# A change to a kernel

A Trainium2 kernel in Tile. Each change is traced through the code before it is run; then its result is given, and at the end why.

## The inputs

From the reference program:

~~~python
D_MODEL = 1024
BATCH = 1
SEQ = 256
DEPTH = 2
GRID_W = 64
MEM_LEN = 256
HEAD_DIM = 64
Q_BLOCK = 128
ROPE_THETA = 10000.0
LN_EPS = 1e-5
RMS_EPS = 1e-6
NA_HEADS = 4
NA_ROWS = 8
NA_COLS = 16
GQA_HEADS = 8
GQA_KV_HEADS = 2
GQA_GROUP = GQA_HEADS // GQA_KV_HEADS
MLA_HEADS = 4
MLA_Q_RANK = 256
MLA_KV_RANK = 128
MLA_NOPE = 64
MLA_ROPE = 32
MLA_V = 64
N_BRANCH = 3
A_WIDTH = NA_HEADS * HEAD_DIM
B_WIDTH = GQA_HEADS * HEAD_DIM
C_WIDTH = MLA_HEADS * MLA_V
IN_SPLITS = (A_WIDTH, A_WIDTH, A_WIDTH,
             B_WIDTH, GQA_KV_HEADS * HEAD_DIM, GQA_KV_HEADS * HEAD_DIM,
             MLA_Q_RANK, MLA_KV_RANK, MLA_ROPE,
             N_BRANCH * D_MODEL)
IN_COLS = sum(IN_SPLITS)
MEM_HEADS = 4
MEM_HEAD_DIM = D_MODEL // MEM_HEADS
D_FF = ((8 * D_MODEL // 3 + 127) // 128) * 128
N_EXPERTS = 8
TOP_K = 2
N_DENSE = (DEPTH + 1) // 2
N_MOE = DEPTH // 2
ALPHA = (2 * DEPTH) ** 0.25
BETA = (8 * DEPTH) ** -0.25
kernel_name = 'hybrid_natten_gqa_mla_moe_encoder'
~~~

The reference program's inputs, by name, type and shape:

~~~text
x: float32 [1, 256, 1024]
mem: float32 [1, 256, 1024]
emb_ln_g: float32 [1024]
emb_ln_b: float32 [1024]
w_in: float32 [2, 1024, 5024]
na_rpb: float32 [2, 4, 15, 31]
gqa_q_norm: float32 [2, 64]
gqa_k_norm: float32 [2, 64]
mla_q_norm: float32 [2, 256]
mla_kv_norm: float32 [2, 128]
mla_w_uq: float32 [2, 256, 384]
mla_w_ukv: float32 [2, 128, 512]
w_proj_a: float32 [2, 256, 1024]
w_proj_b: float32 [2, 512, 1024]
w_proj_c: float32 [2, 256, 1024]
w_out: float32 [2, 1024, 1024]
mem_wq: float32 [2, 1024, 1024]
mem_wkv: float32 [2, 1024, 2048]
mem_wo: float32 [2, 1024, 1024]
ln_g: float32 [2, 3, 1024]
ln_b: float32 [2, 3, 1024]
ffn_w_gu: float32 [1, 1024, 5632]
ffn_w_down: float32 [1, 2816, 1024]
moe_router: float32 [1, 1024, 8]
moe_w_gu: float32 [1, 8, 1024, 5632]
moe_w_down: float32 [1, 8, 2816, 1024]
~~~

## The kernel

This version passes the check below. Parts that the changes do not touch are left out, as marked.

~~~python
from contextlib import ExitStack
import numpy as np
import concourse.bass as bass
import concourse.tile as tile
from concourse import mybir
FT = mybir.dt.float32
FR = mybir.dt.float32r
BF = mybir.dt.bfloat16
I32 = mybir.dt.int32
U32 = mybir.dt.uint32
AF = mybir.ActivationFunctionType
OP = mybir.AluOpType
AX = mybir.AxisListType
PSUM = bass.MemoryType.PSUM
DEPTH, S, D, M = 2, 256, 1024, 256
GRID_W = 64
NA_ROWS, NA_COLS = 8, 16
DFF, E = 2816, 8
ALPHA = float((2 * DEPTH) ** 0.25)
LN_EPS, RMS_EPS = 1e-5, 1e-6
NEG = -1.0e30
CAP = 128
class Pack:
    def __init__(self, name, K, chunks, groups):
        self.name, self.K, self.chunks, self.groups = name, K, chunks, groups
        self.off, o = {}, 0
        for c, (c0, cn) in enumerate(chunks):
            for g, (k0, kn) in enumerate(groups):
                self.off[c, g] = o
                o += 128 * kn * cn
        self.size = o
    def host(self, w, out):
        w3 = w.reshape(self.K // 128, 128, w.shape[1])
        for c, (c0, cn) in enumerate(self.chunks):
            for g, (k0, kn) in enumerate(self.groups):
                o = self.off[c, g]
                out[o:o + 128 * kn * cn].reshape(128, kn, cn)[:] = \
                    w3[k0:k0 + kn, :, c0:c0 + cn].transpose(1, 0, 2)
def cut(a, b, n):
    return [(i, min(n, b - i)) for i in range(a, b, n)]
ALL = [(0, 8)]
P_IN = Pack("w_in", D, [(1536, 256), (1792, 160)] + cut(512, 1536, 256) + cut(0, 512, 256)
            + cut(1952, 5024, 256), ALL)
P_PROJ = Pack("w_proj", D, cut(0, 1024, 256), ALL)
P_OUT = Pack("w_out", D, cut(0, 1024, 256), ALL)
P_Q = Pack("mem_wq", D, cut(0, 1024, 256), ALL)
P_KV = Pack("mem_wkv", D, cut(0, 2048, 256), ALL)
P_O = Pack("mem_wo", D, cut(0, 1024, 256), ALL)
P_FU = Pack("ffn_gu", D, [x for j in range(0, DFF, 256) for x in ((j, 256), (DFF + j, 256))], ALL)
GUC = [x for j in range(6) for x in ((j * 512, min(512, DFF - j * 512)),
                                     (DFF + j * 512, min(512, DFF - j * 512)))]
P_GU = Pack("gu", D, GUC, cut(0, 8, 4))
P_DN = Pack("dn", DFF, cut(0, 1024, 512), cut(0, 22, 4))
MIX = [P_IN, P_PROJ, P_OUT, P_Q, P_KV, P_O]
def _rope(seq, rot):
    t = np.arange(seq)
    row = (t // GRID_W).astype(np.float32)
    col = (t % GRID_W).astype(np.float32)
    n = rot // 4
    inv = (10000.0 ** (-np.arange(n, dtype=np.float32) / np.float32(n))).astype(np.float32)
    ang = np.concatenate([row[:, None] * inv, col[:, None] * inv], axis=-1).astype(np.float32)
    c, s = np.cos(ang), np.sin(ang)
    cc = np.concatenate([c, c], 1).astype(np.float32)
    ss = np.concatenate([-s, s], 1).astype(np.float32)
    return np.ascontiguousarray(np.stack([cc, ss], 1).reshape(2, 128, 2, rot).transpose(1, 0, 2, 3))
def _bias(rpb):
    t = np.arange(S)
    r, c = t // GRID_W, t % GRID_W
    c0 = np.clip(c - NA_COLS // 2, 0, GRID_W - NA_COLS)
    inside = (c[None, :] >= c0[:, None]) & (c[None, :] < c0[:, None] + NA_COLS)
    dr = r[None, :] - r[:, None] + NA_ROWS - 1
    dc = np.clip(c[None, :] - c[:, None] + NA_COLS - 1, 0, 2 * NA_COLS - 2)
    out = np.full((DEPTH, 4, S, S), NEG, np.float32)
    out[:, :, inside] = rpb[:, :, dr[inside], dc[inside]]
    return np.ascontiguousarray(out.reshape(DEPTH, 4, 2, 128, S).transpose(0, 1, 3, 2, 4))
# ... lines 76 to 86 left out
        src = {"w_in": a["w_in"][l], "w_out": a["w_out"][l], "mem_wq": a["mem_wq"][l],
               "mem_wkv": a["mem_wkv"][l], "mem_wo": a["mem_wo"][l],
               "w_proj": np.concatenate([a["w_proj_a"][l], a["w_proj_c"][l], a["w_proj_b"][l]], 0)}
# ... lines 90 to 115 left out
def bcast(ap, off, n):
    return bass.AP(tensor=ap.tensor, offset=ap.offset + off, ap=[[0, 128], [1, n]])
def f32(ap):
    return ap.bitcast(FT)
class K:
    def __init__(self, ctx, tc, I, out):
        self.tc, self.nc, self.I, self.out = tc, tc.nc, I, out
        nc = self.nc
        P = lambda **kw: ctx.enter_context(tc.tile_pool(**kw))
        self.const = P(name="const", bufs=1)
        self.wp = P(name="wp", bufs=3)
        self.tp = P(name="tp", bufs=2)
        self.xp = P(name="xp", bufs=2)
        self.sm = P(name="sm", bufs=4)
        self.mm = P(name="mm", bufs=3, space=PSUM)
        self.ps = P(name="ps", bufs=2, space=PSUM)
        c = self.const
        self.idn = c.tile([128, 128], FT, name="idn")
        nc.sync.dma_start(self.idn, I["eye"])
        self.half = c.tile([128, 1], FT, name="half")
        nc.vector.memset(self.half, -0.5)
        self.raws, self.nraw = [self.wp], 0
        self.cuts = 4
        self.base = {}
        o = 0
# ... lines 141 to 144 left out
    def unit(self, src, base, pk, c, g):
        nc = self.nc
        cn, kn = pk.chunks[c][1], pk.groups[g][1]
        o = base + pk.off[c, g]
        n = kn * cn
        raw = self.raws[self.nraw % len(self.raws)].tile([128, n], FT, name="raw", tag="raw")
        self.nraw += 1
        nc.sync.dma_start(raw, bass.AP(tensor=src.tensor, offset=src.offset + o, ap=[[n, 128], [1, n]]))
        hi = self.wp.tile([128, kn, cn], FR, name="hi", tag="hi")
        lo = self.wp.tile([128, kn, cn], FR, name="lo", tag="lo")
# ... lines 155 to 161 left out
        return hi, lo
    def chunk(self, src, base, pk, c):
        return [(k0, kn, *self.unit(src, base, pk, c, g)) for g, (k0, kn) in enumerate(pk.groups)]
    def mix(self, pk, l, c):
        return self.chunk(self.I["wm"], self.base[pk.name, l], pk, c)
    def mm3(self, out, a, b, first, last, **kw):
        t = self.nc.tensor
        t.matmul(out, a[0], b[0], start=first, stop=False, **kw)
        t.matmul(out, a[0], b[1], start=False, stop=False, **kw)
        t.matmul(out, a[1], b[0], start=False, stop=last, **kw)
    def tm(self, ps, xT, units, t0, c0=0, cn=None, tn=128, K0=0, KT=8):
        for k0, kn, hi, lo in units:
            for k in range(kn):
                kk = k0 + k
                a = [x[:, kk, t0:t0 + tn] for x in xT]
                cols = slice(c0, hi.shape[2] if cn is None else c0 + cn)
                self.mm3(ps, a, (hi[:, k, cols], lo[:, k, cols]), kk == K0, kk == K0 + KT - 1)
    def fm(self, ps, xT, units, b, ks=range(8)):
        for k0, kn, hi, lo in units:
            for k in range(kn):
                kk = k0 + k
                if kk not in ks:
                    continue
                w = (hi[:, k, b * 128:(b + 1) * 128], lo[:, k, b * 128:(b + 1) * 128])
                self.mm3(ps, w, [x[:, kk, :] for x in xT], kk == ks[0], kk == ks[-1])
    def split(self, src, hi, lo, scale=None):
        nc = self.nc
        if scale is None:
            nc.scalar.activation(hi, src, AF.Copy)
            nc.vector.tensor_tensor(lo, src, f32(hi), op=OP.subtract)
        else:
            nc.scalar.activation(hi, src, AF.Copy, scale=scale)
            nc.vector.scalar_tensor_tensor(lo, src, scale, f32(hi), op0=OP.mult, op1=OP.subtract)
    def T8(self, name):
        return [self.tp.tile([128, 8, S], FR, name=name + s, tag="T" + s) for s in "hl"]
    def load_ln(self, i):
        gb = self.xp.tile([128, 2, D], FT, name="gb", tag="gb", bufs=1)
        self.nc.sync.dma_start(gb.rearrange("p a d -> p (a d)"), bcast(self.I["lnv"], i * 2 * D, 2 * D))
        return gb
    def rsqrt(self, out, v, n):
        self.nc.gpsimd.tensor_tensor(out, v, self.half.to_broadcast([128, n]), op=OP.pow)
    def stats(self, y, t, i):
        if t == i == 0:
            self.st = [self.sm.tile([128, 2, 6], FT, name="st") for _ in range(2)]
        self.nc.vector.bn_stats(self.st[t][:, i], y[:, t, i * 512:(i + 1) * 512])
    def ln(self, y, t, gb, out, then=None):
        nc = self.nc
        ag = self.sm.tile([128, 2], FT, name="ag")
        nc.vector.bn_aggr(ag, self.st[t])
        rs = self.sm.tile([128, 2], FT, name="rs")
# ... lines 212 to 221 left out
    def ln_all(self, y, i):
        nc = self.nc
        gb = self.load_ln(i)
        xT = self.T8("xT")
        for t in range(2):
            def transpose(j):
                p = self.ps.tile([128, 4, 128], FT, name="pt", tag="t")
                for b in range(4):
                    c = (4 * j + b) * 128
                    nc.tensor.transpose(p[:, b, :], y[:, t, c:c + 128], self.idn)
                self.split(p, *(z[:, 4 * j:4 * j + 4, t * 128:(t + 1) * 128] for z in xT))
            self.ln(y, t, gb, y, transpose)
        return xT
    def residual(self, units_of, xT, x):
        for i in range(2):
            u = [units_of(2 * i + c) for c in range(2)]
            for t in range(2):
                p = self.mm.tile([128, 2, 256], FT, name="pm", tag="mm")
                for c in range(2):
                    self.tm(p[:, c], xT, u[c], t * 128)
                self.add(x, t, i, p)
    def add(self, x, t, i, p):
        a = x[:, t, i * 512:i * 512 + 512]
        self.nc.vector.scalar_tensor_tensor(a, a, ALPHA, p, op0=OP.mult, op1=OP.add)
        self.stats(x, t, i)
    def fm_unit(self, xT, u):
        p = self.mm.tile([128, 2, S], FT, name="pm", tag="mm")
        for b in range(2):
            self.fm(p[:, b], xT, u, b)
        return p
    def tm_unit(self, xT, u):
        p = self.mm.tile([128, 2, u[0][2].shape[2]], FT, name="pm", tag="mm")
        for t in range(2):
            self.tm(p[:, t], xT, u, t * 128)
        return p
    def head(self, *a):
        self.head_out(*a[:1], self.head_p(*a[:3], *a[4:6]), a[3], a[6])
    def head_p(self, pool, q, k, scale, bias):
        nc = self.nc
        p = self.ps.tile([128, 2, S], FT, name="psc", tag="s")
        n = len(q)
        for t in range(2):
            for i in range(n):
                self.mm3(p[:, t], [z[:, t * 128:(t + 1) * 128] for z in q[i]], k[i], i == 0, i == n - 1)
        nm = self.sm.tile([128, 2], FT, name="nm")
        sm = self.sm.tile([128, 2], FT, name="sums")
        e = pool.tile([128, 2, S], FT, name="e", tag="e", bufs=3 if pool.name.startswith("cr") else 2)
        if bias is not None:
            sc = pool.tile([128, 2, S], FT, name="sc", tag="sc", bufs=2)
            nc.vector.scalar_tensor_tensor(sc, p, scale, bias, op0=OP.mult, op1=OP.add)
            src, scale = sc, 1.0
        else:
            src = p
        nc.vector.tensor_reduce(nm, src, axis=AX.X, op=OP.max, negate=True)
        if scale != 1.0:
            nc.vector.tensor_scalar(nm, nm, scale, None, op0=OP.mult)
        for t in range(2):
            nc.scalar.activation(e[:, t], src[:, t], AF.Exp, bias=nm[:, t:t + 1], scale=scale,
                                 accum_out=sm[:, t:t + 1])
        r = self.sm.tile([128, 2], FT, name="r")
        nc.vector.reciprocal(r, sm)
        for t in range(2):
            nc.vector.tensor_scalar(e[:, t], e[:, t], r[:, t:t + 1], None, op0=OP.mult)
        return e
    def head_out(self, pool, e, v, put):
        nc = self.nc
        pt = self.ps.tile([128, 2, S], FT, name="ptr", tag="t")
        for kt in range(2):
            for t in range(2):
                nc.tensor.transpose(pt[:, kt, t * 128:(t + 1) * 128], e[:, t, kt * 128:(kt + 1) * 128], self.idn)
        eT = [pool.tile([128, 2, S], FR, name="eT" + s, tag="eT" + s, bufs=2) for s in "hl"]
        self.split(pt, *eT)
        dv = v[0].shape[2]
        for j in range((dv + 127) // 128):
            w = min(128, dv)
            o = self.ps.tile([128, S], FT, name="pv", tag="o", bufs=1)
            for kt in range(2):
                self.mm3(o[:w], [z[:, kt, j * 128:j * 128 + w] for z in v], [z[:, kt, :] for z in eT],
                         kt == 0, kt == 1)
            put(j, o[:w])
    def rope(self, pool, out, x, tab, H, n):
        nc = self.nc
        h = n // 2
        cb = tab[:, 0, None, :].to_broadcast([128, H, n])
        t = pool.tile([128, H, n], FT, name="rt", tag="rt", bufs=2)
        for a, b in ((0, h), (h, 0)):
            nc.vector.tensor_tensor(t[:, :, a:a + h], x[:, :, b:b + h],
                                    tab[:, 1, None, a:a + h].to_broadcast([128, H, h]), op=OP.mult)
        nc.vector.tensor_tensor(out, x, cb, op=OP.mult)
        nc.vector.tensor_tensor(out, out, t, op=OP.add)
    def qk(self, A, name):
        return [A.tile([128, 4, S], FR, name=name + z, tag="qk" + z, bufs=3) for z in "hl"]
    def mixer(self, l, x, xT):
        nc, tc, I = self.nc, self.tc, self.I
        with tc.tile_pool(name=f"mx{l}", bufs=1) as A:
            yT = self.T8("yT")
            def put(kt, par):
                def f(j, o):
                    self.split(o, *(z[par * 64:par * 64 + 64, kt, :] for z in yT))
                return f
            cv = [A.tile([128, 2, 4, 64], FR, name="cv" + s) for s in "hl"]
            with tc.tile_pool(name=f"mc{l}", bufs=1) as B:
                cq, ck = self.latent(l, xT, cv, A, B)
            for h in range(4):
                self.head(A, [[z[:96, h] for z in cq]], [[z[:96, h] for z in ck]],
                          [z[:, :, h] for z in cv], 96 ** -0.5, None, put(2 + h // 2, h % 2))
            av = [A.tile([128, 2, 256], FR, name="av" + s) for s in "hl"]
            bv = [A.tile([128, 2, 128], FR, name="bv" + s) for s in "hl"]
            with tc.tile_pool(name=f"mb{l}", bufs=1) as B:
                bq, bk = self.grouped(l, xT, av, bv, A, B)
            for h in range(8):
                o = h // 4 * 64
                self.head(A, [[z[o:o + 64, h % 4] for z in bq]], [[z[o:o + 64, 0] for z in bk]],
                          [z[:, :, o:o + 64] for z in bv], 0.125, None, put(4 + h // 2, h % 2))
            aqk = self.qk(A, "aqk")
            for j in range(2):
                p = self.fm_unit(xT, self.mix(P_IN, l, 6 + j))
                self.split(p, *(z[:, 2 * j:2 * j + 2] for z in aqk))
            for h in range(4):
                o = h % 2 * 64
                b = A.tile([128, 2, S], FT, name="bias", tag="bias", bufs=2)
                nc.sync.dma_start(b, I["bias"][l, h])
                self.head(A, [[z[o:o + 64, h // 2] for z in aqk]], [[z[o:o + 64, 2 + h // 2] for z in aqk]],
                          [z[:, :, h * 64:h * 64 + 64] for z in av], 0.125, b, put(h // 2, h % 2))
            mT = self.T8("mT")
            with tc.tile_pool(name=f"mg{l}", bufs=2) as B:
                for c in range(4):
                    self.merge(l, c, xT, yT, mT, B)
        self.residual(lambda c: self.mix(P_OUT, l, c), mT, x)
    def latent(self, l, xT, cv, A, B):
        nc, I = self.nc, self.I
        tcc = B.tile([128, 2, 2, 32], FT, name="tcc")
        nc.sync.dma_start(tcc, I["rope_c"])
        mg = B.tile([128, 3], FT, name="mg")
        nc.sync.dma_start(mg, I["mg"][l])
        u = [self.mix(P_IN, l, c) for c in range(2)]
        raw = self.wp.tile([128, 2048], FT, name="raw", tag="raw")
        uq, ukv = raw[:, :768].rearrange("p (a n) -> p a n", a=2), raw[:, 768:1280]
        nc.sync.dma_start(uq, I["uq"][l])
        nc.sync.dma_start(ukv, I["ukv"][l])
        uqs = [B.tile([128, 2, 384], FR, name="uq" + s) for s in "hl"]
        for j in range(2):
            self.split(uq[:, j], uqs[0][:, j], uqs[1][:, j], scale=mg[:, j:j + 1])
        ukvs = [B.tile([128, 512], FR, name="ukv" + s) for s in "hl"]
        self.split(ukv, *ukvs, scale=mg[:, 2:3])
        z3 = B.tile([128, 2, 416], FT, name="z3")
        cT = [B.tile([128, 3, S], FR, name="cT" + s) for s in "hl"]
        zq = B.tile([128, 2, 4, 96], FT, name="zq")
        kf = B.tile([128, 2, 4, 96], FT, name="kf")
        kr = B.tile([128, 2, 1, 32], FT, name="kr")
        junk = B.tile([128, 256], FT, name="junk")
        cq, ck = self.qk(A, "cq"), self.qk(A, "ck")
        for c, (c0, cn) in enumerate(((0, 256), (256, 160))):
            nc.scalar.activation(z3[:, :, c0:c0 + cn], self.tm_unit(xT, u[c]), AF.Copy)
        for t in range(2):
            ts = slice(t * 128, t * 128 + 128)
            ss = self.sm.tile([128, 2], FT, name="ss")
            nc.scalar.activation(junk[:, :256], z3[:, t, :256], AF.Square, accum_out=ss[:, 0:1])
            nc.scalar.activation(junk[:, :128], z3[:, t, 256:384], AF.Square, accum_out=ss[:, 1:2])
            for j in range(2):
                nc.vector.tensor_scalar(ss[:, j:j + 1], ss[:, j:j + 1], 1.0 / (256, 128)[j], RMS_EPS,
                                        op0=OP.mult, op1=OP.add)
            rs = self.sm.tile([128, 2], FT, name="rs2")
            self.rsqrt(rs, ss, 2)
            p = self.ps.tile([128, 4, 128], FT, name="pt", tag="t")
            for j in range(3):
                nc.tensor.transpose(p[:, j, :], z3[:, t, j * 128:j * 128 + 128], self.idn)
            self.split(p[:, :3], cT[0][:, :, ts], cT[1][:, :, ts])
            p = self.ps.tile([128, 512], FT, name="pu", tag="s")
            for j in range(2):
                self.mm3(p[:, :384], [z[:, j, ts] for z in cT], [z[:, j] for z in uqs], j == 0, j == 1)
            nc.scalar.activation(zq[:, t].rearrange("p h d -> p (h d)"), p[:, :384], AF.Copy, scale=rs[:, 0:1])
            p = self.ps.tile([128, 4, 2, 64], FT, name="pu", tag="s")
            self.mm3(p.rearrange("p a b c -> p (a b c)"), [z[:, 2, ts] for z in cT], ukvs, True, True)
            nc.scalar.activation(kf[:, t, :, :64], p[:, :, 0], AF.Copy, scale=rs[:, 1:2])
            nc.scalar.activation(cv[0][:, t], p[:, :, 1], AF.Copy, scale=rs[:, 1:2])
            nc.vector.scalar_tensor_tensor(cv[1][:, t], p[:, :, 1], rs[:, 1:2], f32(cv[0][:, t]),
                                           op0=OP.mult, op1=OP.subtract)
            self.rope(B, zq[:, t, :, 64:], zq[:, t, :, 64:], tcc[:, t], 4, 32)
            self.rope(B, kr[:, t], z3[:, t, None, 384:416], tcc[:, t], 1, 32)
            nc.vector.tensor_copy(kf[:, t, :, 64:], kr[:, t].to_broadcast([128, 4, 32]))
            for src, dst in ((zq, cq), (kf, ck)):
                p = self.ps.tile([128, 4, 128], FT, name="pt", tag="t")
                for h in range(4):
                    nc.tensor.transpose(p[:96, h, :], src[:, t, h], self.idn)
                self.split(p[:96], *(z[:96, :, ts] for z in dst))
        return cq, ck
    def grouped(self, l, xT, av, bv, A, B):
        nc, I = self.nc, self.I
        gqk = B.tile([128, 4, 64], FT, name="gqk")
        nc.sync.dma_start(gqk.rearrange("p a d -> p (a d)"), bcast(I["gqk"], l * 256, 256))
        tb = B.tile([128, 2, 2, 64], FT, name="tb")
        nc.sync.dma_start(tb, I["rope_b"])
        tab = [B.tile([128, 2, 2, 64], FT, name=f"tab{i}") for i in range(2)]
        for i in range(2):
            for t in range(2):
                nc.gpsimd.tensor_tensor(tab[i][:, t], tb[:, t], gqk[:, 2 * i:2 * i + 2], op=OP.mult)
        z2 = B.tile([128, 2, 640], FT, name="z2")
        junk = B.tile([128, 640], FT, name="junk")
        for c in range(4):
            p = self.tm_unit(xT, self.mix(P_IN, l, 2 + c))
            if c == 0:
                self.split(p, *av)
            elif c < 3:
                nc.scalar.activation(z2[:, :, c * 256 - 256:c * 256], p, AF.Copy)
            else:
                nc.scalar.activation(z2[:, :, 512:], p[:, :, :128], AF.Copy)
                self.split(p[:, :, 128:], *bv)
        bq = self.qk(A, "bq")
        bk = [A.tile([128, 1, S], FR, name="bk" + s) for s in "hl"]
        for t in range(2):
            ts = slice(t * 128, t * 128 + 128)
            zt = z2[:, t].rearrange("p (h d) -> p h d", d=64)
            nc.scalar.activation(junk, z2[:, t], AF.Square)
            ss = self.sm.tile([128, 10], FT, name="ss10")
            nc.vector.tensor_reduce(ss, junk.rearrange("p (h d) -> p h d", d=64), axis=AX.X, op=OP.add)
            nc.vector.tensor_scalar(ss, ss, 1.0 / 64, RMS_EPS, op0=OP.mult, op1=OP.add)
            rs = self.sm.tile([128, 10], FT, name="rs10")
            self.rsqrt(rs, ss, 10)
            qp = B.tile([128, 4, 2, 64], FT, name="qp")
            for i, (h0, H) in enumerate(((0, 8), (8, 2))):
                self.rope(B, zt[:, h0:h0 + H], zt[:, h0:h0 + H], tab[i][:, t], H, 64)
            nc.vector.tensor_tensor(qp.rearrange("p a b d -> p b a d"),
                                    zt[:, :8].rearrange("p (b a) d -> p b a d", b=2),
                                    rs[:, :8].rearrange("p (b a) -> p b a", b=2)[:, :, :, None]
                                    .to_broadcast([128, 2, 4, 64]), op=OP.mult)
            nc.vector.tensor_tensor(zt[:, 8:], zt[:, 8:], rs[:, 8:, None].to_broadcast([128, 2, 64]), op=OP.mult)
            p = self.ps.tile([128, 4, 128], FT, name="pt", tag="t")
            for j in range(4):
                nc.tensor.transpose(p[:, j, :], qp[:, j].rearrange("p b d -> p (b d)"), self.idn)
            self.split(p, *(z[:, :, ts] for z in bq))
            p = self.ps.tile([128, 4, 128], FT, name="pt", tag="t")
            nc.tensor.transpose(p[:, 0, :], z2[:, t, 512:640], self.idn)
            self.split(p[:, 0], *(z[:, 0, ts] for z in bk))
        return bq, bk
    def merge(self, l, c, xT, yT, mT, B):
        nc = self.nc
        gt = B.tile([128, 3, 2, S], FT, name="gt")
        for i in range(3):
            nc.scalar.activation(gt[:, i], self.fm_unit(xT, self.mix(P_IN, l, 8 + 4 * i + c)), AF.Tanh, scale=0.5)
        u = self.mix(P_PROJ, l, c)
        m = B.tile([128, 2, S], FT, name="m")
        for i, ks in ((0, range(0, 2)), (1, range(4, 8)), (2, range(2, 4))):
            p = self.mm.tile([128, 2, S], FT, name="pm", tag="mm")
            for b in range(2):
                self.fm(p[:, b], yT, u, b, ks)
            if i == 0:
                nc.vector.scalar_tensor_tensor(m, gt[:, i], 1.0, p, op0=OP.add, op1=OP.mult)
            else:
                t = B.tile([128, 2, S], FT, name="mt")
                nc.vector.scalar_tensor_tensor(t, gt[:, i], 1.0, p, op0=OP.add, op1=OP.mult)
                nc.vector.tensor_tensor(m, m, t, op=OP.add)
        self.split(m, *(z[:, 2 * c:2 * c + 2] for z in mT), scale=0.5)
    def mem_start(self, l, A):
        raw = self.wp.tile([128, 8, M], FT, name="memr", tag="raw")
        self.nc.sync.dma_start(raw, self.I["memT"])
        self.mT, self.kT, self.v = ([A.tile(shape, FR, name=name + s) for s in "hl"] for name, shape in (
            ("mem", [128, 8, M]), ("mk", [128, 8, M]), ("mv", [128, 2, D])))
        self.split(raw, *self.mT)
    def mem_k(self, l, c):
        self.split(self.fm_unit(self.mT, self.mix(P_KV, l, c)), *(z[:, 2 * c:2 * c + 2] for z in self.kT))
    def mem_v(self, l, c):
        self.split(self.tm_unit(self.mT, self.mix(P_KV, l, 4 + c)),
                   *(z[:, :, c * 256:c * 256 + 256] for z in self.v))
    def cross(self, l, x, xT, A):
        for c in range(4):
            self.mem_k(l, c)
        qT = self.T8("qT")
        for c in range(4):
            self.split(self.fm_unit(xT, self.mix(P_Q, l, c)), *(z[:, 2 * c:2 * c + 2] for z in qT))
        oT = self.T8("oT")
        def out(h, e):
            def put(j, o):
                self.split(o, *(z[:, 2 * h + j, :] for z in oT))
            self.head_out(A, e, [z[:, :, h * 256:h * 256 + 256] for z in self.v], put)
        before = None
        for h in range(4):
            e = self.head_p(A, [[z[:, 2 * h + i] for z in qT] for i in range(2)],
                            [[z[:, 2 * h + i] for z in self.kT] for i in range(2)], 256 ** -0.5, None)
# ... lines 501 to 506 left out
    def ffn(self, x, xT):
        nc, tc, I = self.nc, self.tc, self.I
        with tc.tile_pool(name="ff", bufs=2) as A:
            hT = [A.tile([128, 22, S], FR, name="hT" + s, bufs=1) for s in "hl"]
            for j in range(11):
                sa = A.tile([128, 2, S], FT, name="sa")
                nc.scalar.activation(sa, self.fm_unit(xT, self.chunk(I["wf"], 0, P_FU, 2 * j)), AF.Silu)
                h = A.tile([128, 2, S], FT, name="h")
# ... lines 515 to 517 left out
            p = {(t, c): (self.ps if t else self.mm).tile([128, 512], FT, name="pd", tag="s" if t else "mm")
# ... lines 519 to 527 left out
    def route(self, x, xT, A):
        nc, I = self.nc, self.I
        wr = A.tile([128, 8, E], FT, name="wr")
        nc.sync.dma_start(wr, I["wr"])
        wrs = A.tile([128, 8, 2, E], FR, name="wrs")
        self.split(wr, wrs[:, :, 0], wrs[:, :, 1])
        ji = A.tile([128, 128], I32, name="ji")
        nc.gpsimd.iota(ji, pattern=[[1, 128]], base=0, channel_multiplier=-1)
        before = A.tile([128, 128], BF, name="before")
        nc.vector.tensor_scalar(before, ji, 0.0, None, op0=OP.is_gt)
        ones = A.tile([128, 128], BF, name="ones")
        nc.vector.memset(ones, 1.0)
        io = A.tile([128, S], FT, name="io")
        nc.gpsimd.iota(io, pattern=[[1, S]], base=0, channel_multiplier=0, allow_small_or_imprecise_dtypes=True)
        self.io = io
        sel = A.tile([128, 2, E], BF, name="sel")
        gate = A.tile([128, 2, E], FT, name="gate")
        for t in range(2):
            p = self.ps.tile([128, 2, E], FT, name="pr", tag="t")
            for k in range(8):
                for i in range(2):
                    nc.tensor.matmul(p, xT[i][:, k, t * 128:t * 128 + 128], wrs[:, k],
                                     start=k == 0 and i == 0, stop=k == 7 and i == 1)
            lg = self.sm.tile([128, 2, E], FT, name="lg")
            nc.vector.tensor_copy(lg[:, 0], p[:, 0])
            nc.vector.tensor_tensor(lg[:, 1], lg[:, 0], p[:, 1], op=OP.add)
            mx = self.sm.tile([128, 8], FT, name="mx")
            ix = self.sm.tile([128, 8], U32, name="ix")
            nc.vector.max(mx, lg[:, 1])
            nc.vector.max_index(ix, mx, lg[:, 1])
            fx = self.sm.tile([128, 8], FT, name="fx")
            nc.vector.tensor_copy(fx, ix)
            w = self.sm.tile([128, 4], FT, name="w")
# ... lines 561 to 565 left out
            oh = self.sm.tile([128, 2, E], FT, name="oh")
# ... lines 567 to 571 left out
        pos = A.tile([128, 2, E], FT, name="pos")
        for t in range(2):
            p = self.ps.tile([128, 2, E], FT, name="pr", tag="t")
# ... lines 575 to 579 left out
        p = self.ps.tile([128, 2, E], FT, name="pr", tag="t")
        for t in range(2):
            nc.tensor.matmul(p[:, 0], ones, sel[:, t], start=not t, stop=bool(t))
        most = A.tile([128, 1], FT, name="most")
        nc.vector.tensor_reduce(most, p[:, 0], axis=AX.X, op=OP.max)
        self.over = A.tile([128, 1], I32, name="over")
        nc.vector.tensor_copy(self.over, most)
        gs = A.tile([128, 2, E, 2], FR, name="gs")
        self.split(gate, gs[:, :, :, 0], gs[:, :, :, 1])
        xs = [A.tile([128, 2, D], FR, name="xs" + s) for s in "hl"]
        self.split(x, *xs)
        return pos, gs, xs
    def experts(self, c, pos, gs, xs, acc, A):
        down = None
        for e in range(E):
            if e % 2 == 0:
                pair = self.gather(c, e, pos, xs, A)
                pair["ys"] = [A.tile([128, 2, D], FR, name="ys" + s, bufs=1) for s in "hl"]
            one = dict(pair, e=e, i=e % 2, xe=[z[:, :, e % 2 * CAP:(e % 2 + 1) * CAP] for z in pair["xg"]])
            for j in range(6):
                hT = self.up(one, j, A)
                if down:
                    self.down(*down, gs, acc)
                down = (one, j, hT)
        self.down(*down, gs, acc)
    def gather(self, c, e, pos, xs, A):
        nc = self.nc
        sl = A.tile([128, 2, 2, CAP], FR, name="sl")
# ... lines 608 to 611 left out
        xg = self.T8("xg")
        p = [None, None]
        for k in range(8):
            for i in range(2):
                if k % 2 == 0:
                    p[i] = self.mm.tile([128, 2, 2 * CAP], FT, name="pg", tag="mm")
# ... lines 618 to 623 left out
        st = A.tile([128, 2, S], FR, name="st")
        p = self.ps.tile([128, 2, S], FT, name="pst", tag="t")
# ... lines 626 to 630 left out
    def up(self, x, j, A):
        nc, I = self.nc, self.I
        base = x["e"] * (P_GU.size + P_DN.size)
        n = P_GU.chunks[2 * j][1]
        nb = n // 128
        pa = self.mm.tile([128, 512], FT, name="pm", tag="mm")
        self.tm(pa[:, :n], x["xe"], self.chunk(I["we"], base, P_GU, 2 * j), 0)
        sa = A.tile([128, 512], FT, name="sa")
        nc.scalar.activation(sa[:, :n], pa[:, :n], AF.Silu)
        pg = self.mm.tile([128, 512], FT, name="pm", tag="mm")
        self.tm(pg[:, :n], x["xe"], self.chunk(I["we"], base, P_GU, 2 * j + 1), 0)
        h = A.tile([128, 512], FT, name="h")
        nc.vector.tensor_tensor(h[:, :n], sa[:, :n], pg[:, :n], op=OP.mult)
        p = self.ps.tile([128, 4, 128], FT, name="pht", tag="t")
        for b in range(nb):
            nc.tensor.transpose(p[:, b], h[:, b * 128:b * 128 + 128], self.idn)
        hT = [A.tile([128, 4, CAP], FR, name="hT" + s, bufs=3) for s in "hl"]
        self.split(p[:, :nb], *(z[:, :nb] for z in hT))
        return hT
    def down(self, x, j, hT, gs, acc):
        nc, I = self.nc, self.I
        e, i = x["e"], x["i"]
        base = e * (P_GU.size + P_DN.size) + P_GU.size
        nb = P_DN.groups[j][1]
        if j == 0:
            self.py = [self.ps.tile([128, 512], FT, name="py", tag="s") for _ in range(2)]
        for cc in range(2):
            hi, lo = self.unit(I["we"], base, P_DN, cc, j)
            for k in range(nb):
                self.mm3(self.py[cc], [z[:, k] for z in hT], (hi[:, k], lo[:, k]), j == k == 0, j == 5 and k == nb - 1)
        if j < 5:
            return
        p = self.ps.tile([128, 2], FT, name="pgt", tag="t")
        for t in range(2):
            nc.tensor.matmul(p, x["sl"][:, t, i], gs[:, t, e], start=not t, stop=bool(t))
        g2 = self.sm.tile([128, 2], FT, name="g2")
        nc.vector.tensor_copy(g2, p)
        g = self.sm.tile([128, 1], FT, name="g1")
        nc.vector.tensor_tensor(g, g2[:, 0:1], g2[:, 1:2], op=OP.add)
        ys, st = x["ys"], x["st"]
        for cc in range(2):
            self.split(self.py[cc], *(z[:, i, cc * 512:cc * 512 + 512] for z in ys), scale=g)
        if i == 0:
            return
        for t in range(2):
            for cc in range(2):
                p = self.ps.tile([128, 512], FT, name="psct", tag="t")
                for i in range(2):
                    for j in range(2):
                        nc.tensor.matmul(p, st[:, i, t * 128:t * 128 + 128], ys[j][:, i, cc * 512:cc * 512 + 512],
                                         start=i + j == 0, stop=i + j == 2)
                a = acc[:, t, cc * 512:cc * 512 + 512]
                nc.vector.tensor_tensor(a, a, p, op=OP.add)
    def finish(self, acc, A, name):
        o = self.tp.tile([128, 2, D], FT, name="o" + name, tag="Th")
        gb = self.load_ln(3 * DEPTH)
        for t in range(2):
            for i in range(2):
                self.stats(acc, t, i)
            self.ln(acc, t, gb, o)
            self.nc.sync.dma_start(self.out[t * 128:(t + 1) * 128, :], o[:, t])
    def moe(self, x, xT):
        nc, tc = self.nc, self.tc
        with tc.tile_pool(name="moec", bufs=1) as C:
# ... lines 695 to 697 left out
            with tc.tile_pool(name="moe0", bufs=2) as A:
                self.raws, self.cuts = [self.wp, self.wp, self.wp, A], 1
                self.experts(0, pos, gs, xs, acc, A)
                self.raws = [self.wp]
                self.finish(acc, A, "a")
            over = nc.values_load(self.over[0:1, 0:1], min_val=0, max_val=S)
            with tc.If(over > CAP):
                with tc.tile_pool(name="moe1", bufs=2) as A:
                    self.experts(1, pos, gs, xs, acc, A)
                    self.finish(acc, A, "b")
    def run(self):
        nc, tc, I = self.nc, self.tc, self.I
        x = self.xp.tile([128, 2, D], FT, name="x", bufs=1)
# ... lines 711 to 714 left out
        xT = self.ln_all(x, 0)
        for l in range(DEPTH):
            self.mixer(l, x, xT)
            with tc.tile_pool(name=f"cr{l}", bufs=1) as A:
# ... lines 719 to 727 left out
def build(tc, I, out):
    with ExitStack() as ctx:
        K(ctx, tc, I, out).run()
def kernel(**inputs):
    import concourse.bacc as bacc
    from concourse.bass_utils import run_bass_kernel_spmd
    nc = bacc.Bacc("TRN2", target_bir_lowering=False, num_devices=1)
    arrays = {f"in_{k}": v for k, v in lay_out(inputs).items()}
    I = {k[3:]: nc.dram_tensor(k, v.shape, mybir.dt.from_np(v.dtype), kind="ExternalInput").ap()
         for k, v in arrays.items()}
    out = nc.dram_tensor("out", (S, D), FT, kind="ExternalOutput").ap()
    with tile.TileContext(nc) as tc:
        build(tc, I, out)
    r = run_bass_kernel_spmd(nc, [arrays], core_ids=[0])
    return np.asarray(r.results[0]["out"]).reshape(1, S, D)
~~~

## The check

Each version is built for the chip and then run in the instruction-level simulator with its race detector on. The run must end, and the outputs must be finite and agree with the reference within bounds. A version can fail by a data race, a semaphore race, a deadlock, NaN or inf, wrong values, a read of memory that it has not written, or a refusal by the build. The simulator fills memory that was never written with NaN and refuses most reads of bytes that still belong to an earlier tile. Tile gives a tile its slot at its first write; tiles of one tag take their slots in the order in which the code first writes them, while other ready work may be reordered; a deadlock over slots is found when the kernel is built.

## Change 1, to the kernel above

~~~diff
--- before.py
+++ after.py
@@ -124,7 +124,8 @@
         P = lambda **kw: ctx.enter_context(tc.tile_pool(**kw))
         self.const = P(name="const", bufs=1)
         self.wp = P(name="wp", bufs=3)
-        self.tp = P(name="tp", bufs=2)
+        self.tp = P(name="tp", bufs=1)
+        self.nT = 0
         self.xp = P(name="xp", bufs=2)
         self.sm = P(name="sm", bufs=4)
         self.mm = P(name="mm", bufs=3, space=PSUM)
@@ -134,7 +135,7 @@
         nc.sync.dma_start(self.idn, I["eye"])
         self.half = c.tile([128, 1], FT, name="half")
         nc.vector.memset(self.half, -0.5)
-        self.raws, self.nraw = [self.wp], 0
+        self.raws, self.nraw = [(self.wp, "raw")], 0
         self.cuts = 4
         self.base = {}
         o = 0
@@ -147,7 +148,8 @@
         cn, kn = pk.chunks[c][1], pk.groups[g][1]
         o = base + pk.off[c, g]
         n = kn * cn
-        raw = self.raws[self.nraw % len(self.raws)].tile([128, n], FT, name="raw", tag="raw")
+        pool, tag = self.raws[self.nraw % len(self.raws)]
+        raw = pool.tile([128, n], FT, name="raw", tag=tag)
         self.nraw += 1
         nc.sync.dma_start(raw, bass.AP(tensor=src.tensor, offset=src.offset + o, ap=[[n, 128], [1, n]]))
         hi = self.wp.tile([128, kn, cn], FR, name="hi", tag="hi")
@@ -192,8 +194,9 @@
         else:
             nc.scalar.activation(hi, src, AF.Copy, scale=scale)
             nc.vector.scalar_tensor_tensor(lo, src, scale, f32(hi), op0=OP.mult, op1=OP.subtract)
-    def T8(self, name):
-        return [self.tp.tile([128, 8, S], FR, name=name + s, tag="T" + s) for s in "hl"]
+    def T8(self, name, move=1):
+        self.nT += move
+        return [self.tp.tile([128, 8, S], FR, name=name + s, tag=f"T{self.nT % 2}{s}") for s in "hl"]
     def load_ln(self, i):
         gb = self.xp.tile([128, 2, D], FT, name="gb", tag="gb", bufs=1)
         self.nc.sync.dma_start(gb.rearrange("p a d -> p (a d)"), bcast(self.I["lnv"], i * 2 * D, 2 * D))
@@ -255,8 +258,8 @@
             self.tm(p[:, t], xT, u, t * 128)
         return p
     def head(self, *a):
-        self.head_out(*a[:1], self.head_p(*a[:3], *a[4:6]), a[3], a[6])
-    def head_p(self, pool, q, k, scale, bias):
+        self.head_out(a[0], self.head_p(*a[:3], a[4]), a[3], a[5])
+    def head_p(self, pool, q, k, bias):
         nc = self.nc
         p = self.ps.tile([128, 2, S], FT, name="psc", tag="s")
         n = len(q)
@@ -268,16 +271,13 @@
         e = pool.tile([128, 2, S], FT, name="e", tag="e", bufs=3 if pool.name.startswith("cr") else 2)
         if bias is not None:
             sc = pool.tile([128, 2, S], FT, name="sc", tag="sc", bufs=2)
-            nc.vector.scalar_tensor_tensor(sc, p, scale, bias, op0=OP.mult, op1=OP.add)
-            src, scale = sc, 1.0
+            nc.vector.tensor_tensor(sc, p, bias, op=OP.add)
+            src = sc
         else:
             src = p
         nc.vector.tensor_reduce(nm, src, axis=AX.X, op=OP.max, negate=True)
-        if scale != 1.0:
-            nc.vector.tensor_scalar(nm, nm, scale, None, op0=OP.mult)
-        for t in range(2):
-            nc.scalar.activation(e[:, t], src[:, t], AF.Exp, bias=nm[:, t:t + 1], scale=scale,
-                                 accum_out=sm[:, t:t + 1])
+        for t in range(2):
+            nc.scalar.activation(e[:, t], src[:, t], AF.Exp, bias=nm[:, t:t + 1], accum_out=sm[:, t:t + 1])
         r = self.sm.tile([128, 2], FT, name="r")
         nc.vector.reciprocal(r, sm)
         for t in range(2):
@@ -303,7 +303,7 @@
         nc = self.nc
         h = n // 2
         cb = tab[:, 0, None, :].to_broadcast([128, H, n])
-        t = pool.tile([128, H, n], FT, name="rt", tag="rt", bufs=2)
+        t = pool.tile([128, H, n], FT, name="rt", tag="sc", bufs=2)
         for a, b in ((0, h), (h, 0)):
             nc.vector.tensor_tensor(t[:, :, a:a + h], x[:, :, b:b + h],
                                     tab[:, 1, None, a:a + h].to_broadcast([128, H, h]), op=OP.mult)
@@ -324,7 +324,7 @@
                 cq, ck = self.latent(l, xT, cv, A, B)
             for h in range(4):
                 self.head(A, [[z[:96, h] for z in cq]], [[z[:96, h] for z in ck]],
-                          [z[:, :, h] for z in cv], 96 ** -0.5, None, put(2 + h // 2, h % 2))
+                          [z[:, :, h] for z in cv], None, put(2 + h // 2, h % 2))
             av = [A.tile([128, 2, 256], FR, name="av" + s) for s in "hl"]
             bv = [A.tile([128, 2, 128], FR, name="bv" + s) for s in "hl"]
             with tc.tile_pool(name=f"mb{l}", bufs=1) as B:
@@ -332,21 +332,21 @@
             for h in range(8):
                 o = h // 4 * 64
                 self.head(A, [[z[o:o + 64, h % 4] for z in bq]], [[z[o:o + 64, 0] for z in bk]],
-                          [z[:, :, o:o + 64] for z in bv], 0.125, None, put(4 + h // 2, h % 2))
+                          [z[:, :, o:o + 64] for z in bv], None, put(4 + h // 2, h % 2))
             aqk = self.qk(A, "aqk")
             for j in range(2):
                 p = self.fm_unit(xT, self.mix(P_IN, l, 6 + j))
-                self.split(p, *(z[:, 2 * j:2 * j + 2] for z in aqk))
+                self.split(p, *(z[:, 2 * j:2 * j + 2] for z in aqk), scale=None if j else 0.125)
             for h in range(4):
                 o = h % 2 * 64
                 b = A.tile([128, 2, S], FT, name="bias", tag="bias", bufs=2)
                 nc.sync.dma_start(b, I["bias"][l, h])
                 self.head(A, [[z[o:o + 64, h // 2] for z in aqk]], [[z[o:o + 64, 2 + h // 2] for z in aqk]],
-                          [z[:, :, h * 64:h * 64 + 64] for z in av], 0.125, b, put(h // 2, h % 2))
+                          [z[:, :, h * 64:h * 64 + 64] for z in av], b, put(h // 2, h % 2))
             mT = self.T8("mT")
             with tc.tile_pool(name=f"mg{l}", bufs=2) as B:
                 for c in range(4):
-                    self.merge(l, c, xT, yT, mT, B)
+                    self.merge(l, c, xT, yT, mT, A, B)
         self.residual(lambda c: self.mix(P_OUT, l, c), mT, x)
     def latent(self, l, xT, cv, A, B):
         nc, I = self.nc, self.I
@@ -364,46 +364,45 @@
             self.split(uq[:, j], uqs[0][:, j], uqs[1][:, j], scale=mg[:, j:j + 1])
         ukvs = [B.tile([128, 512], FR, name="ukv" + s) for s in "hl"]
         self.split(ukv, *ukvs, scale=mg[:, 2:3])
-        z3 = B.tile([128, 2, 416], FT, name="z3")
-        cT = [B.tile([128, 3, S], FR, name="cT" + s) for s in "hl"]
-        zq = B.tile([128, 2, 4, 96], FT, name="zq")
-        kf = B.tile([128, 2, 4, 96], FT, name="kf")
+        z3 = [A.tile([128, 2, n], FT, name="z3", tag="sc", bufs=2) for n in (256, 160)]
         kr = B.tile([128, 2, 1, 32], FT, name="kr")
-        junk = B.tile([128, 256], FT, name="junk")
         cq, ck = self.qk(A, "cq"), self.qk(A, "ck")
-        for c, (c0, cn) in enumerate(((0, 256), (256, 160))):
-            nc.scalar.activation(z3[:, :, c0:c0 + cn], self.tm_unit(xT, u[c]), AF.Copy)
+        for c in range(2):
+            nc.scalar.activation(z3[c], self.tm_unit(xT, u[c]), AF.Copy)
         for t in range(2):
             ts = slice(t * 128, t * 128 + 128)
             ss = self.sm.tile([128, 2], FT, name="ss")
-            nc.scalar.activation(junk[:, :256], z3[:, t, :256], AF.Square, accum_out=ss[:, 0:1])
-            nc.scalar.activation(junk[:, :128], z3[:, t, 256:384], AF.Square, accum_out=ss[:, 1:2])
-            for j in range(2):
-                nc.vector.tensor_scalar(ss[:, j:j + 1], ss[:, j:j + 1], 1.0 / (256, 128)[j], RMS_EPS,
-                                        op0=OP.mult, op1=OP.add)
+            junk = A.tile([128, 256], FT, name="junk", tag="e", bufs=2)
+            nc.scalar.activation(junk, z3[0][:, t], AF.Square, accum_out=ss[:, 0:1])
+            nc.scalar.activation(junk[:, :128], z3[1][:, t, :128], AF.Square, accum_out=ss[:, 1:2])
+            for j, (n, w) in enumerate(((256, 96.0), (128, 1.0))):
+                nc.vector.tensor_scalar(ss[:, j:j + 1], ss[:, j:j + 1], w / n, w * RMS_EPS, op0=OP.mult, op1=OP.add)
             rs = self.sm.tile([128, 2], FT, name="rs2")
             self.rsqrt(rs, ss, 2)
             p = self.ps.tile([128, 4, 128], FT, name="pt", tag="t")
             for j in range(3):
-                nc.tensor.transpose(p[:, j, :], z3[:, t, j * 128:j * 128 + 128], self.idn)
-            self.split(p[:, :3], cT[0][:, :, ts], cT[1][:, :, ts])
+                nc.tensor.transpose(p[:, j, :], z3[j // 2][:, t, j % 2 * 128:j % 2 * 128 + 128], self.idn)
+            cT = [A.tile([128, 3, 128], FR, name="cT" + s, tag="eT" + s, bufs=2) for s in "hl"]
+            self.split(p[:, :3], *cT)
+            zq = A.tile([128, 4, 96], FT, name="zq", tag="bias", bufs=2)
+            kf = A.tile([128, 4, 96], FT, name="kf", tag="bias", bufs=2)
             p = self.ps.tile([128, 512], FT, name="pu", tag="s")
             for j in range(2):
-                self.mm3(p[:, :384], [z[:, j, ts] for z in cT], [z[:, j] for z in uqs], j == 0, j == 1)
-            nc.scalar.activation(zq[:, t].rearrange("p h d -> p (h d)"), p[:, :384], AF.Copy, scale=rs[:, 0:1])
+                self.mm3(p[:, :384], [z[:, j] for z in cT], [z[:, j] for z in uqs], j == 0, j == 1)
+            nc.scalar.activation(zq.rearrange("p h d -> p (h d)"), p[:, :384], AF.Copy, scale=rs[:, 0:1])
             p = self.ps.tile([128, 4, 2, 64], FT, name="pu", tag="s")
-            self.mm3(p.rearrange("p a b c -> p (a b c)"), [z[:, 2, ts] for z in cT], ukvs, True, True)
-            nc.scalar.activation(kf[:, t, :, :64], p[:, :, 0], AF.Copy, scale=rs[:, 1:2])
+            self.mm3(p.rearrange("p a b c -> p (a b c)"), [z[:, 2] for z in cT], ukvs, True, True)
+            nc.scalar.activation(kf[:, :, :64], p[:, :, 0], AF.Copy, scale=rs[:, 1:2])
             nc.scalar.activation(cv[0][:, t], p[:, :, 1], AF.Copy, scale=rs[:, 1:2])
             nc.vector.scalar_tensor_tensor(cv[1][:, t], p[:, :, 1], rs[:, 1:2], f32(cv[0][:, t]),
                                            op0=OP.mult, op1=OP.subtract)
-            self.rope(B, zq[:, t, :, 64:], zq[:, t, :, 64:], tcc[:, t], 4, 32)
-            self.rope(B, kr[:, t], z3[:, t, None, 384:416], tcc[:, t], 1, 32)
-            nc.vector.tensor_copy(kf[:, t, :, 64:], kr[:, t].to_broadcast([128, 4, 32]))
+            self.rope(A, zq[:, :, 64:], zq[:, :, 64:], tcc[:, t], 4, 32)
+            self.rope(A, kr[:, t], z3[1][:, t, None, 128:], tcc[:, t], 1, 32)
+            nc.vector.tensor_copy(kf[:, :, 64:], kr[:, t].to_broadcast([128, 4, 32]))
             for src, dst in ((zq, cq), (kf, ck)):
                 p = self.ps.tile([128, 4, 128], FT, name="pt", tag="t")
                 for h in range(4):
-                    nc.tensor.transpose(p[:96, h, :], src[:, t, h], self.idn)
+                    nc.tensor.transpose(p[:96, h, :], src[:, h], self.idn)
                 self.split(p[:96], *(z[:96, :, ts] for z in dst))
         return cq, ck
     def grouped(self, l, xT, av, bv, A, B):
@@ -435,12 +434,13 @@
             nc.scalar.activation(junk, z2[:, t], AF.Square)
             ss = self.sm.tile([128, 10], FT, name="ss10")
             nc.vector.tensor_reduce(ss, junk.rearrange("p (h d) -> p h d", d=64), axis=AX.X, op=OP.add)
-            nc.vector.tensor_scalar(ss, ss, 1.0 / 64, RMS_EPS, op0=OP.mult, op1=OP.add)
+            nc.vector.tensor_scalar(ss[:, :8], ss[:, :8], 64 * RMS_EPS, None, op0=OP.add)
+            nc.vector.tensor_scalar(ss[:, 8:], ss[:, 8:], 1.0 / 64, RMS_EPS, op0=OP.mult, op1=OP.add)
             rs = self.sm.tile([128, 10], FT, name="rs10")
             self.rsqrt(rs, ss, 10)
-            qp = B.tile([128, 4, 2, 64], FT, name="qp")
+            qp = B.tile([128, 4, 2, 64], FT, name="qp", tag="qp")
             for i, (h0, H) in enumerate(((0, 8), (8, 2))):
-                self.rope(B, zt[:, h0:h0 + H], zt[:, h0:h0 + H], tab[i][:, t], H, 64)
+                self.rope(A, zt[:, h0:h0 + H], zt[:, h0:h0 + H], tab[i][:, t], H, 64)
             nc.vector.tensor_tensor(qp.rearrange("p a b d -> p b a d"),
                                     zt[:, :8].rearrange("p (b a) d -> p b a d", b=2),
                                     rs[:, :8].rearrange("p (b a) -> p b a", b=2)[:, :, :, None]
@@ -454,13 +454,13 @@
             nc.tensor.transpose(p[:, 0, :], z2[:, t, 512:640], self.idn)
             self.split(p[:, 0], *(z[:, 0, ts] for z in bk))
         return bq, bk
-    def merge(self, l, c, xT, yT, mT, B):
+    def merge(self, l, c, xT, yT, mT, A, B):
         nc = self.nc
         gt = B.tile([128, 3, 2, S], FT, name="gt")
         for i in range(3):
             nc.scalar.activation(gt[:, i], self.fm_unit(xT, self.mix(P_IN, l, 8 + 4 * i + c)), AF.Tanh, scale=0.5)
         u = self.mix(P_PROJ, l, c)
-        m = B.tile([128, 2, S], FT, name="m")
+        m = A.tile([128, 2, S], FT, name="m", tag="e", bufs=2)
         for i, ks in ((0, range(0, 2)), (1, range(4, 8)), (2, range(2, 4))):
             p = self.mm.tile([128, 2, S], FT, name="pm", tag="mm")
             for b in range(2):
@@ -468,7 +468,7 @@
             if i == 0:
                 nc.vector.scalar_tensor_tensor(m, gt[:, i], 1.0, p, op0=OP.add, op1=OP.mult)
             else:
-                t = B.tile([128, 2, S], FT, name="mt")
+                t = A.tile([128, 2, S], FT, name="mt", tag="sc", bufs=2)
                 nc.vector.scalar_tensor_tensor(t, gt[:, i], 1.0, p, op0=OP.add, op1=OP.mult)
                 nc.vector.tensor_tensor(m, m, t, op=OP.add)
         self.split(m, *(z[:, 2 * c:2 * c + 2] for z in mT), scale=0.5)
@@ -488,7 +488,7 @@
             self.mem_k(l, c)
         qT = self.T8("qT")
         for c in range(4):
-            self.split(self.fm_unit(xT, self.mix(P_Q, l, c)), *(z[:, 2 * c:2 * c + 2] for z in qT))
+            self.split(self.fm_unit(xT, self.mix(P_Q, l, c)), *(z[:, 2 * c:2 * c + 2] for z in qT), scale=256 ** -0.5)
         oT = self.T8("oT")
         def out(h, e):
             def put(j, o):
@@ -497,7 +497,7 @@
         before = None
         for h in range(4):
             e = self.head_p(A, [[z[:, 2 * h + i] for z in qT] for i in range(2)],
-                            [[z[:, 2 * h + i] for z in self.kT] for i in range(2)], 256 ** -0.5, None)
+                            [[z[:, 2 * h + i] for z in self.kT] for i in range(2)], None)
             self.mem_v(l, h)
             if before:
                 out(*before)
@@ -540,14 +540,18 @@
         io = A.tile([128, S], FT, name="io")
         nc.gpsimd.iota(io, pattern=[[1, S]], base=0, channel_multiplier=0, allow_small_or_imprecise_dtypes=True)
         self.io = io
+        p = self.ps.tile([2 * E, S], FT, name="plt", tag="o", bufs=1)
+        for k in range(8):
+            for i in range(2):
+                nc.tensor.matmul(p, wrs[:, k].rearrange("p a e -> p (a e)"), xT[i][:, k, :],
+                                 start=k == 0 and i == 0, stop=k == 7 and i == 1)
+        lt = A.tile([2 * E, S], FT, name="lt")
+        nc.vector.tensor_copy(lt, p)
         sel = A.tile([128, 2, E], BF, name="sel")
         gate = A.tile([128, 2, E], FT, name="gate")
         for t in range(2):
             p = self.ps.tile([128, 2, E], FT, name="pr", tag="t")
-            for k in range(8):
-                for i in range(2):
-                    nc.tensor.matmul(p, xT[i][:, k, t * 128:t * 128 + 128], wrs[:, k],
-                                     start=k == 0 and i == 0, stop=k == 7 and i == 1)
+            nc.tensor.transpose(p.rearrange("p a e -> p (a e)"), lt[:, t * 128:t * 128 + 128], self.idn[:16, :16])
             lg = self.sm.tile([128, 2, E], FT, name="lg")
             nc.vector.tensor_copy(lg[:, 0], p[:, 0])
             nc.vector.tensor_tensor(lg[:, 1], lg[:, 0], p[:, 1], op=OP.add)
@@ -587,7 +591,10 @@
         gs = A.tile([128, 2, E, 2], FR, name="gs")
         self.split(gate, gs[:, :, :, 0], gs[:, :, :, 1])
         xs = [A.tile([128, 2, D], FR, name="xs" + s) for s in "hl"]
-        self.split(x, *xs)
+        for t in range(2):
+            for i in range(2):
+                cs = slice(i * 512, i * 512 + 512)
+                self.split(x[:, t, cs], *(z[:, t, cs] for z in xs))
         return pos, gs, xs
     def experts(self, c, pos, gs, xs, acc, A):
         down = None
@@ -598,6 +605,7 @@
             one = dict(pair, e=e, i=e % 2, xe=[z[:, :, e % 2 * CAP:(e % 2 + 1) * CAP] for z in pair["xg"]])
             for j in range(6):
                 hT = self.up(one, j, A)
+                self.cuts = 1
                 if down:
                     self.down(*down, gs, acc)
                 down = (one, j, hT)
@@ -609,7 +617,7 @@
             for i in range(2):
                 nc.vector.tensor_scalar(sl[:, t, i], self.io[:, CAP * c:CAP * c + CAP], pos[:, t, e + i:e + i + 1],
                                         None, op0=OP.is_equal)
-        xg = self.T8("xg")
+        xg = self.T8("xg", 0)
         p = [None, None]
         for k in range(8):
             for i in range(2):
@@ -682,7 +690,7 @@
                 a = acc[:, t, cc * 512:cc * 512 + 512]
                 nc.vector.tensor_tensor(a, a, p, op=OP.add)
     def finish(self, acc, A, name):
-        o = self.tp.tile([128, 2, D], FT, name="o" + name, tag="Th")
+        o = self.tp.tile([128, 2, D], FT, name="o" + name, tag=f"T{self.nT % 2}h")
         gb = self.load_ln(3 * DEPTH)
         for t in range(2):
             for i in range(2):
@@ -696,9 +704,10 @@
             acc = x
             nc.vector.tensor_scalar(acc, x, ALPHA, None, op0=OP.mult)
             with tc.tile_pool(name="moe0", bufs=2) as A:
-                self.raws, self.cuts = [self.wp, self.wp, self.wp, A], 1
+                T = f"T{(self.nT + 1) % 2}"
+                self.raws = [(self.wp, "raw")] * 3 + [(A, "raw")] * 2 + [(self.tp, T + s) for s in "hl"]
                 self.experts(0, pos, gs, xs, acc, A)
-                self.raws = [self.wp]
+                self.raws = [(self.wp, "raw")]
                 self.finish(acc, A, "a")
             over = nc.values_load(self.over[0:1, 0:1], min_val=0, max_val=S)
             with tc.If(over > CAP):
~~~

### Trace

1. Hunks in order, touches only.
- `tp` goes to `bufs=1`; `nT` added. `raws` becomes (pool, tag) pairs; `unit` picks the pool and tag.
- `T8`: tags `T0h/T0l/T1h/T1l` by parity of `nT`.
- `head`, `head_p`: scale removed; bias added by `tensor_tensor`; Exp with default scale.
- `rope`: temporary moves to tag `sc`, `bufs=2`.
- `mixer`: head arguments, `aqk` q scaled by 0.125, `merge` also gets A.
- `latent`: `z3` becomes two tiles of A tag `sc`; `junk` on `e`; `cT` on `eTh/eTl`; `zq`, `kf` on `bias`; ropes get pool A; weight 96 in `ss`.
- `grouped`: q statistic unscaled, `qp` tag named, ropes get A.
- `merge`: `m` on `e`, `mt` on `sc`.
- `cross`: `qT` scaled by 1/16.
- `route`: transposed logits in PSUM tag `o`, `lt`, `xs` split into four parts.
- `experts` sets `cuts = 1`; `gather` uses `T8("xg", 0)`; `finish` takes the parity tag; `moe` gets seven raw sources.

2. T tags. Is a live tile ever displaced? The first xT has nT=1 (T1), yT 2 (T0), mT 3 (T1). mT's first write is the `split` in `merge` c=0, while gates c=1..3 still read xT. Earlier, three tiles on two slots had the same dependence. m(0) and m(1) fill both `e` slots and m(2) waits. The c=2 product for i=0 holds one `mm` bank, but i=1 and i=2 drain into `mt` without m, so two banks remain for the c=3 gates. Those end xT's reads, and mT can be written. `m` and `mt` keep two slots each, so this closes.

3. Cross on layer 0: xT nT=4 (T0), qT 5 (T1, after mT), oT 6 (T0, after xT). xT's last printed read is the P_Q loop, before oT's first write. Closes for the printed lines; `run` and `cross` are partly left out.

4. Scales. Exp now computes exp(p - max p), with p scaled beforehand. The q statistic for latent is (96·sum/256 + 96·eps)^-0.5, which is rsqrt(mean+eps)/sqrt(96). For grouped, (sum + 64·eps)^-0.5 is rsqrt(mean+eps)/8. P_IN chunk 6 covers columns 0..255, the four neighbourhood q heads, and j=0 scales by 0.125. Cross has 256^-0.5. Values agree.

5. `latent`, tag `sc` in A. Lines:
`z3 = [A.tile([128, 2, n], FT, name="z3", tag="sc", bufs=2) for n in (256, 160)]`
`nc.scalar.activation(z3[c], self.tm_unit(xT, u[c]), AF.Copy)`
After these writes z3[0] occupies one slot and z3[1] the other. Size is 2 KiB at most and fits; the count is two of two.

6. Trip t=0. `junk` takes one of two `e` slots. PSUM tag `t` tile number 1 is filled by three transposes and drained into `cT`. `zq` and `kf` take the two `bias` slots. Two `pu` tiles go through tag `s`. Then
`self.rope(A, zq[:, :, 64:], zq[:, :, 64:], tcc[:, t], 4, 32)`
runs `t = pool.tile([128, H, n], FT, name="rt", tag="sc", bufs=2)` and its first `tensor_tensor` writes `rt`. This is a third tile of tag `sc`. Which slot is free? None, until z3[0] or z3[1] has seen its last read.

7. Last reads of z3. z3[0]: in trip t=1, `nc.scalar.activation(junk, z3[0][:, t], ...)` and the transposes with j=0,1, since `z3[j // 2]` is z3[0] there. z3[1]: in trip t=1, `nc.scalar.activation(junk[:, :128], z3[1][:, t, :128], ...)`, the transpose j=2 and `self.rope(A, kr[:, t], z3[1][:, t, None, 128:], ...)`. So the t=0 `rt` needs at least the t=1 transposes of z3[0] to have run.

8. Can those transposes run ahead of the t=0 rope? Inputs are ready and `junk` has a second slot. Their output is `p = self.ps.tile([128, 4, 128], FT, name="pt", tag="t")`, number 4 of tag `t`. Numbers 2 and 3 are the t=0 tiles in `for src, dst in ((zq, cq), (kf, ck))`. Tiles of one tag are first written in code order, so number 4 must follow number 2. Number 2's first write is `nc.tensor.transpose(p[:96, h, :], src[:, h], self.idn)` with h=0, src=zq, reading all 96 columns, 64..95 included. Those columns are what the t=0 rope reads and rewrites using `rt`.

9. The cycle: first write of t=0 `rt` ← release of z3[0] ← t=1 transposes into `t` number 4 ← first write of number 2 ← zq after rope ← `rt`. The z3[1] route is worse: its last read is the t=1 kr rope, itself needing a later `rt`. Does the removed code show what prevented this? Yes: `rt` had its own tag `rt` in B with two slots, and z3 was a single separate tile in B. Nothing now stands between them. This is met in layer 0, during slot allocation.

10. `grouped`: `rt` on `sc` there, z3 released by then and no other `sc` tile live. No fault of its own. Its tiles are 8·64·4 = 2048 bytes, the tag's maximum.

11. `route`: matmul output is [16, 256] fp32, 1 KiB of one bank; stationary `wrs[:, k]` gives 16 columns. `lt` is fully written before the transposes, and `idn[:16, :16]` matches 16 input partitions. The `xs` split covers t and both 512-column halves. Closes.

12. `moe` raws: if nT is 14 there, xg and `o` use T0 and the raws use T1. Each raw is at most 4·512·4 = 8192 bytes, a T tile's size. xg for the next pair waits for `up` of the previous one, earlier in the code, so no cycle arises. The number of `ln_all` calls is partly left out, but the two tags differ by construction. `cuts` is consumed in left-out lines of `unit`; no finding rests on it.

13. Weighing. The scale moves, T tags and expert raws close. The `sc` tag in `latent` does not: two resident z3 tiles fill both slots, the rope temporary needs a third, and the in-order first writes of PSUM tag `t` bar the only way to free one. The cycle holds on every schedule that keeps that order, so the forecast is a slot deadlock reported when the kernel is built.

Verdict before the run: it deadlocks (chance of passing: 5 in 100).

### Result

The version deadlocked.

~~~text
DeadlockException: Deadlock detected!
Tile gb_3946 (needed by I-3947, InstDMACopy from kernel.py::202) is waiting for a slot of tag 'gb' (without tag= or offset=, a tile's tag is its name) of pool 'xp' (bufs=1); all of that tag's slots are held by gb_2703.
Tile rt_326 (needed by I-327, InstTensorTensor from kernel.py::308) is waiting for a slot of tag 'sc' of pool 'mx0' (bufs=2); all of that tag's slots are held by z3_186, z3_187.
Tile pm_1171 (needed by I-1172, InstMatmult from kernel.py::171) is waiting for a slot of tag 'mm' of pool 'mm' (bufs=3); all of that tag's slots are held by pm_640, pm_700, pm_760.
Tile hi_1507 (needed by I-1509, InstActivation from kernel.py::161) is waiting for a slot of tag 'hi' (without tag= or offset=, a tile's tag is its name) of pool 'wp' (bufs=3); all of that tag's slots are held by hi_1163, hi_1224, hi_1447.
Tile raw_1697 (needed by I-1698, InstDMACopy from kernel.py::154) is waiting for a slot of tag 'raw' (without tag= or offset=, a tile's tag is its name) of pool 'wp' (bufs=3); all of that tag's slots are held by raw_1505, raw_1565, raw_1625.
If the tiles on a line above must be live at the same time, raise bufs= for their tag or give some of them another tag.
  line 748, in kernel: with tile.TileContext(nc) as tc:
~~~

## Trying a fix

Steps 5 to 9 found this: `rt_326` is the t=0 rope temporary of `latent`, refused tag `sc` of `mx0` because `z3_186` and `z3_187` hold both slots. A repair can give these temporaries slots apart from `z3`; pool B, which still encloses both calls, supplies them.

~~~diff
--- before.py
+++ after.py
@@ -397,6 +397,6 @@
             nc.vector.scalar_tensor_tensor(cv[1][:, t], p[:, :, 1], rs[:, 1:2], f32(cv[0][:, t]),
                                            op0=OP.mult, op1=OP.subtract)
-            self.rope(A, zq[:, :, 64:], zq[:, :, 64:], tcc[:, t], 4, 32)
-            self.rope(A, kr[:, t], z3[1][:, t, None, 128:], tcc[:, t], 1, 32)
+            self.rope(B, zq[:, :, 64:], zq[:, :, 64:], tcc[:, t], 4, 32)
+            self.rope(B, kr[:, t], z3[1][:, t, None, 128:], tcc[:, t], 1, 32)
             nc.vector.tensor_copy(kf[:, :, 64:], kr[:, t].to_broadcast([128, 4, 32]))
             for src, dst in ((zq, cq), (kf, ck)):
~~~

Tag `sc` of B then holds only rope temporaries, each released by its add, so `z3` may stay in A through t=1. B gains two slots of at most 512 bytes per partition, but has lost the old `z3`, `cT`, `zq`, `kf` and `junk`. The ropes of `grouped` follow the last `z3` reads. The `gb`, `pm`, `hi` and `raw` lines look like later work queued behind the same stall. A hidden fault in the expert raws or T tags remains a smaller risk. Chance of passing: 89 in 100.

The patched version passed the check.

The run confirms that the build completes and the outputs agree; the patched version was not run on a chip. The patch cures the fault and adds no order. It gives up a small part of the change: in `latent` the temporaries leave the shared tag for two 512-byte slots per partition in B. Restoring a separate tag in `rope` is another place to mend.

## Why change 1 failed

The deciding rule is the stated one: a tile takes its slot at its first write, and tiles of one tag are first written in code order, so later work of a PSUM tag cannot pass an earlier tile that is itself blocked. Before the change, `rt` had two slots of a tag of its own, and `z3` was one tile under its own name.

On a chip. The build stops while the instructions are being ordered, so no program exists and nothing reaches a chip.

The trace in hindsight. The cause was reached, and steps 5 to 9 decided it. Step 10 gives 2048 bytes for all `rt` tiles of `grouped`; that holds for the eight-head tiles, while the two-head ones need 2·64·4 = 512, and the tag's maximum stands. Recounted and correct are the 8192-byte raws, the seven raw sources, and nT 14 with one `ln_all` before each `mixer`, `cross` and feed-forward part. Steps 3 and 12 rested partly on left-out lines of `cross`, `moe` and `run`. No second fault was named. The failing build does not test steps 2, 3, 4, 11 and 12; the patched version keeps those lines and passed, which settles them for the check.

To carry over. When a short-lived temporary is moved onto a tag shared with longer-lived tiles, list which tiles of that tag are still to be read at the temporary's first write. If they fill `bufs`, check whether their last readers wait, through data or the order of first writes of any tag, the shared one included, on the temporary itself.
